# A change to a kernel

A Trainium2 kernel in raw Bass. Each change is traced through the code before it is run; then its result is given, and at the end why.

## The inputs

From the reference program:

~~~python
D_MODEL = 1024
BATCH = 1
SEQ = 512
DEPTH = 1
D_BRANCH = 512
N_BRANCHES = 3
EPS = 1e-6
GMLP_CHUNK = 128
GMLP_GROUPS = 4
GMLP_GDIM = D_BRANCH // GMLP_GROUPS
GLA_HEADS = 4
GLA_DK = D_BRANCH // 2 // GLA_HEADS
GLA_DV = D_BRANCH // GLA_HEADS
GLA_GATE_RANK = 16
GLA_GATE_TAU = 16.0
GLA_CHUNK = 64
DSA_HEADS = 4
DSA_HDIM = D_BRANCH // DSA_HEADS
DSA_IDX_HEADS = 4
DSA_IDX_DIM = 64
DSA_QBLOCK = 128
DSA_TOPK_MAX = 256
N_BUCKETS = 32
MAX_DISTANCE = 128
N_GROUPS = 4
EXPERTS_PER_GROUP = 4
N_EXPERTS = N_GROUPS * EXPERTS_PER_GROUP
D_EXPERT = 256
TOPK_IN_GROUP = 2
IN_SIZES = (
    D_BRANCH, D_BRANCH,
    GLA_HEADS * GLA_DK, GLA_HEADS * GLA_DK,
    GLA_HEADS * GLA_DV, GLA_HEADS * GLA_DV,
    GLA_GATE_RANK,
    DSA_HEADS * DSA_HDIM, DSA_HEADS * DSA_HDIM, DSA_HEADS * DSA_HDIM,
    DSA_IDX_HEADS * DSA_IDX_DIM, DSA_IDX_DIM, DSA_IDX_HEADS,
    N_BRANCHES * D_MODEL,
)
N_IN = sum(IN_SIZES)
N_META = 16
BLOCK_Q = 128
META_PAD = BLOCK_Q - N_META
def setup_inputs(seed=0):
    out = dict(first_inputs(seed))
    for name, value in second_inputs(seed + 1).items():
        if name != "x":
            out[name + "_2"] = value
    return out
def setup_inputs(seed=0):
    import zlib
    import numpy as np
    out = dict(_drawn_inputs(seed))
    spreads = {}
    factors = {'gmlp_ln_g': 4.503,
     'gmlp_ln_b': 22.964,
     'gmlp_b_s': 2.959,
     'gla_b_gate': 6.052,
     'gla_norm_g': 3.163,
     'dsa_qnorm_g': 8.0,
     'dsa_knorm_g': 8.0,
     'b_branch_gate': 4.775,
     'b_group': 51.369,
     'b_router': 44.499,
     'b_forget_2': 4.888,
     'g_ffn2_post_2': 3.684,
     'rel_bias': 4.629}
    for name, (base, spread) in spreads.items():
        noise = np.random.default_rng([zlib.crc32(name.encode()), seed]).standard_normal(out[name].shape)
        drawn = base * np.exp(spread * noise) if base else spread * noise
        out[name] = __import__('jax').numpy.asarray(drawn.astype(out[name].dtype))
    for name, factor in factors.items():
        out[name] = (out[name] * factor).astype(out[name].dtype)
    return out
~~~

## The kernel

This version passes the check below. Parts that the changes do not touch are left out, as marked.

~~~python
from contextlib import ExitStack
import numpy as np
import concourse.bass as bass
from concourse import mybir
F32 = mybir.dt.float32
F32R = mybir.dt.float32r
ALU = mybir.AluOpType
ACT = mybir.ActivationFunctionType
AX = mybir.AxisListType.X
P = 128
D = 1024
SQ_OWN = 3
KT = D // P
SEQ = 512
META = 16
TALL = SEQ + META
NTOK = SEQ // P
DB = 512
BT = DB // P
EPS = 1e-6
RING = 3
CH = 2048
# ... lines 23 to 33 left out
CHUNK = 64
SUB = 16
# ... lines 36 to 50 left out
CONV_ROW = 48
# ... lines 52 to 57 left out
class PsumWalk:
# ... lines 59 to 61 left out
        self.more = 0
    def claim(self):
        if self.g >= SLOTS:
            self.eng.wait_ge(self.free[self.g % SLOTS], self.g // SLOTS + self.more)
        return self.g % SLOTS
    def made(self, ins):
        ins.then_inc(self.ready[self.g % SLOTS], 1)
        self.g += 1
    def arrive(self):
        self.eng.wait_ge(self.ready[self.g % SLOTS], self.g // SLOTS + 1 + self.more)
        return self.g % SLOTS
    def release(self, ins):
        ins.then_inc(self.free[self.g % SLOTS], 1)
        self.g += 1
    def skip(self, n=1):
        self.g += n
    def wait_released(self, g):
        self.eng.wait_ge(self.free[g % SLOTS], g // SLOTS + 1 + self.more)
    def wait_made(self, g):
        self.eng.wait_ge(self.ready[g % SLOTS], g // SLOTS + 1 + self.more)
class Link:
    def __init__(self, eng, sem):
        self.eng, self.sem, self.n, self.more = eng, sem, 0, 0
    def mark(self, ins):
        self.n += 1
        ins.then_inc(self.sem, 1)
        return self.n
    def wait(self, n=None):
        self.eng.wait_ge(self.sem, (self.n if n is None else n) + self.more)
    def __call__(self, ins):
        self.mark(ins)
        self.wait()
def token_groups(T):
    return (P, T // P) if T <= 512 else (T // 6, 6)
def halves(T):
    return [(0, T)] if T <= 512 else [(0, T // 2), (T // 2, T // 2)]
def build(nc, a, one_hot, out):
    with ExitStack() as ctx:
        BASE = 1280
        names = {}
        def at(name, off, shape, dt=F32):
            names[name] = off
            return nc.alloc_sbuf_tensor_at(name, [P] + list(shape), dt, offset=off)
        def sem(name):
# ... lines 106 to 114 stand in the diff
        HH_AT = B
        HH = at("HH", B, [KT, TALL], F32R); B += KT * TALL * 4
        HL_AT = B
        HL = at("HL", B, [KT, TALL], F32R); B += KT * TALL * 4
        ident = at("ident", B, [P]); B += 512
        ones = at("ones", B, [P]); B += 512
        tri = at("tri", B, [P]); B += 512
        outside = at("outside", B, [P]); B += 512
        C1 = at("C1", B, [P]); B += 512
# ... lines 124 to 129 stand in the diff
        c_act = at("c_act", B, [KT]); B += 32
        iw = at("iw", B, [NTOK, 4]); B += 64
        b_fox = at("b_fox", B, [8]); B += 32
        relb = at("relb", B, [4]); B += 32
        eps = at("eps", B, [8]); B += 32
        gain1 = at("gain1", B, [KT]); B += 32
        gain2 = at("gain2", B, [KT]); B += 32
        tri2 = at("tri2", B, [CHUNK]); B += 256
        nmax = at("nmax", B, [32]); B += 128
        den = at("den", B, [32]); B += 128
        rden = at("rden", B, [32]); B += 128
        stats = at("stats", B, [NTOK, 6]); B += 96
        mv = at("mv", B, [NTOK, 2]); B += 32
        rstd = at("rstd", B, [NTOK]); B += 32
        ebl = at("ebl", B, [2, 8]); B += 64
        b_route = at("b_route", B, [32]); B += 128
        rsc = at("rsc", B, [32]); B += 128
        A0 = B
        room = nc.sbuf_usable_end - A0
        def ar(name, off, shape, dt=F32):
            assert off + int(np.prod(shape)) * 4 <= room, (name, off, room)
            return at(name, A0 + off, shape, dt)
        def hf(name, off, shape, dt=F32):
            assert off + int(np.prod(shape)) * 4 <= 3 * KT * TALL * 4
            return at(name, HF_OFF + off, shape, dt)
# ... lines 155 to 219 left out
        XSH = hf("XSH", 0, [NTOK, KT, P], F32R)
        XSL = hf("XSL", 16384, [NTOK, KT, P], F32R)
# ... lines 222 to 226 left out
        YSH = hf("YSH", KT * TALL * 4, [NTOK, D], F32R)
        YSL = [ar(f"YSL{j}", off, [D], F32R) for j, off in enumerate((36864, 65536, 73216, 49152))]
# ... lines 229 to 231 left out
        rt = ar("rt", 69952, [16, NTOK, 4])
        rp = ar("rp", 70976, [NTOK, 16])
        cmb = ar("cmb", 71232, [NTOK, 16])
        wtab = ar("wtab", 71488, [NTOK * 16])
        rq = ar("rq", 71744, [8, 24])
# ... lines 237 to 261 stand in the diff
        free = [sem(f"psum_free{s}") for s in range(SLOTS)]
        w_in_sem = [sem(f"chunk_landed{s}") for s in range(RING)]
        hi_done = sem("chunk_hi_done")
        split = sem("chunk_split")
        begun = sem("chunk_begun")
# ... lines 267 to 295 left out
        r_ready = sem("residual_tile_ready")
        lg_ready = sem("logits_ready")
        p_ready = sem("probs_ready")
        pn_ready = sem("probs_normed")
        gla_dve = sem("gla_factors_ready")
# ... lines 301 to 306 stand in the diff
        yl_ready = sem("y_lo_ready")
        merged_ready = sem("merged_ready")
        moe_act = sem("swiglu_act_ready")
        area_free = sem("projection_tiles_taken")
        h2_ready = sem("h2_tile_ready")
# ... lines 312 to 344 left out
        MOD_TILE = 13
        MOD_PE = (1, 3, 5)
        MODS_AT = [2] + [1] * 14 + [0] * 2
        SMALL_TILE = 24
        n_p1, n_m1, n_wo = len(P1), 18, 4
# ... lines 350 to 356 stand in the diff
        def mod_dve(n):
            return n - sum(m < n for m in MOD_PE)
        def mod_slot(n):
            if n < MOD1:
                x = (n + 2) % 4
                return (mod_more[:, x - 2] if x >= 2 else mod_raw[:, x]), mod_in[x], 16 * (n // 4 + 1)
            return mod_raw[:, n % 2], mod_in[n % 2], 16 * (n // 2 - 1)
        @block.sync
        def _(sp):
            count = [0, 0]
# ... lines 367 to 373 stand in the diff
            def cols(name, c0):
                load(wk(name)[:, :, c0:c0 + 256], KT, 256)
            def load_mod(n):
                if 4 <= n < MOD1 and n - 4 not in MOD_PE:
# ... lines 378 to 385 left out
            def row(name, r, n, tile, src=None):
                s = src if src is not None else a[name].rearrange("a (r n) -> (a r) n", n=P)
# ... lines 388 to 405 left out
            sp.dma_start(meta_sb[0:META, :], a["meta_tokens_2"]).then_inc(oh_in, 16)
# ... lines 407 to 414 left out
            sp.dma_start(b_route[:, 0:4], a["b_group"][0:1, :].to_broadcast([P, 4])).then_inc(small_in, 16)
            sp.dma_start(b_route[:, 4:20], a["b_router"][0:1, :].to_broadcast([P, 16])).then_inc(small_in, 16)
# ... lines 417 to 437 left out
            sp.dma_start(ln_rows[:, 0, :], a["gmlp_ln_g"][0:1, :].to_broadcast([P, DB])).then_inc(gm_in, 16)
            sp.dma_start(ln_rows[:, 1, :], a["gmlp_ln_b"][0:1, :].to_broadcast([P, DB])).then_inc(gm_in, 16)
            sp.dma_start(bs_rows[:, :, :], a["gmlp_b_s"].rearrange("a g t -> a (g t)").to_broadcast([P, 4 * P])
                         .rearrange("p (g t) -> p g t", g=4)).then_inc(gm_in, 16)
            def merge_loads(w_gate, gate0, w_up, n_br):
                for mq in range(2):
                    c0 = count[0]
# ... lines 445 to 455 left out
            def swiglu_loads(gate, up, down, units):
                load(gate(0), KT, 256)
                load(up(0), KT, 256)
                c0 = count[0]
# ... lines 460 to 521 left out
        def _(pool):
            pool.memset(ident[:, :], 0.0).then_inc(consts, 1)
            pool.memset(ones[:, :], 1.0).then_inc(consts, 1)
            pool.memset(outside[:, :], 0.0).then_inc(consts, 1)
# ... lines 526 to 534 left out
            def split_chunk(c, s, more=0):
                pool.wait_ge(hi_done, c + 1 + more * RING)
                pool.tensor_tensor(w_lo[:, s, :], w_raw[:, s, :], w_hi[:, s, :].bitcast(F32), ALU.subtract).then_inc(split, 1)
# ... lines 538 to 556 left out
        def _(pe):
            W = PsumWalk(pe, ready, free)
            mm = nc.tensor.matmul
            cur = {"c": 0, "more": 0}
            def begin_chunk():
                c = cur["c"]
                pe.wait_ge(split, c + 1 + cur["more"])
# ... lines 564 to 566 left out
            def product(o, l, r, **k):
                ins = mm(o, l, r, **k)
                if cur["fresh"]:
                    ins.then_inc(begun, 1)
# ... lines 571 to 579 left out
            def fm_chunk(nk, mt, rh, rl_, T):
# ... lines 581 to 583 left out
                for m in range(mt):
                    s = W.claim()
                    for k in range(nk):
                        cs = slice(P * m, P * m + P)
# ... lines 588 to 607 left out
            def spread_rms(c0, T):
                G, J = token_groups(T)
                s = W.claim()
                for j in range(J):
                    bank, col = (0, G * j) if T <= 512 else (j // 3, G * (j % 3))
# ... lines 613 to 615 left out
            def sum_squares(T, sq, last=KT - 1):
                G, J = token_groups(T)
# ... lines 618 to 748 left out
            def attention(combos, logits, keys, pr, pT, values, o):
                N = len(combos)
                for n in range(N + 3):
                    if n < N:
                        s = W.claim()
                        W.made(logits(s, *combos[n]))
                    if 0 <= n - 2 < N:
                        i, h = combos[n - 2]
                        att["n"] += 1
                        pe.wait_ge(pn_ready, att["n"])
                        s = W.claim()
                        for c0, kt, kn in keys(i):
                            bank, col = (0, P * kt) if kt < 4 else (1, 0)
                            ins = nc.tensor.transpose(PS[0:kn, s, bank, col:col + P], pr[:, (n - 2) % 3, c0:c0 + kn], ident[:, :])
                        att[n - 2] = W.g
                        W.made(ins)
                    if 0 <= n - 3 < N:
                        i, h = combos[n - 3]
                        W.wait_released(att[n - 3])
                        s = W.claim()
                        ks = keys(i)
                        for x, (c0, kt, kn) in enumerate(ks):
                            ins = mm(o(s, h), values(kt, kn, h), pT[0:kn, (n - 3) % 2, kt, :], start=x == 0, stop=x == len(ks) - 1)
                        W.made(ins)
# ... lines 773 to 784 left out
            for j in range(2):
                pe.wait_ge(gla_dve, j + 1)
                for hh in range(2):
                    s = W.claim()
                    hp = slice(64 * hh, 64 * hh + 64)
# ... lines 790 to 811 left out
            for h in range(4):
                s = W.claim()
                j, hp = h // 2, slice(64 * (h % 2), 64 * (h % 2) + 64)
# ... lines 815 to 826 left out
            def merge(n_br, yh, yl, t0_):
                rh_, rl_ = h_operands(t0_, SEQ)
                for mq in range(2):
                    c0, g0 = cur["c"], W.g
# ... lines 831 to 971 left out
            def swiglu(units, T, t0_):
# ... lines 973 to 977 left out
                def down(n, par, more=0):
                    pe.wait_ge(moe_act, base + n + 1 + more)
                    fm_chunk(2, KT, lambda k: ah[:, par, k, 0:T], lambda k: al[:, par, k, 0:T], T)
                up()
                c0, g0 = cur["c"], W.g
# ... lines 983 to 1002 left out
            tok5 = [(META + P * t, P) for t in range(NTOK)] + [(0, META)]
            full, real = h_operands(0, TALL), h_operands(META, SEQ)
            for n_p, (kind, c0) in enumerate(P2):
                if n_p == FORGET_AT:
                    s = W.claim()
                    for k in range(KT):
# ... lines 1009 to 1044 stand in the diff
            norm(SEQ)
            await_h(now=False)
            swiglu(FF_UNITS, SEQ, 0)
            norm(SEQ)
            pe.wait_ge(r_done, 1)
            for t in range(NTOK):
                for half in range(2):
                    s = W.claim()
                    for k in range(4):
                        ins = nc.tensor.transpose(PS[:, s, 0, P * k:P * k + P],
                                                  R[:, 4 * half + k, META + P * t:META + P * t + P], ident[:, :])
                    W.made(ins)
            assert cur["c"] == NCHUNK
        @block.scalar
        def _(act):
# ... lines 1060 to 1063 left out
            def ps(s, T=SEQ):
                return PS[:, s, 0, 0:T] if T <= 512 else PS[:, s, 0:2, 0:T // 2]
            def sv(ap, T):
                return ap if T <= 512 else ap.rearrange("p (b n) -> p b n", b=2)
            def evac(out_, func=ACT.Copy, src=None, **k):
                s = W.arrive()
                W.release(af(out_, ps(s) if src is None else src(s), func, **k))
            def root(T):
                G, J = token_groups(T)
                s = W.arrive()
                W.release(af(rsc[0:G, 0:J], PS[0:G, s, 0, 0:J], ACT.Sqrt, scale=1.0 / D, bias=eps[0:G, 0:1]))
            def norm(T, src, shift=None, split=True, tiles=True):
                for k in range(KT):
# ... lines 1077 to 1081 left out
                    af(Hf[:, k, 0:T], src(k), ACT.Square).then_inc(sq_ready, 1)
# ... lines 1083 to 1086 left out
            def shift_and_split(T, shift=None):
                for k in range(KT):
# ... lines 1089 to 1095 left out
                    af(HH[:, k, 0:T], Hf[:, k, 0:T], ACT.Copy).then_inc(hh_ready, 1)
            hi = {"c": 0, "rounds": 0}
            def next_hi():
# ... lines 1099 to 1102 left out
                act.wait_ge(w_in_sem[c % RING], 16 * (c // RING + 1) + rounds * 16)
                if c >= RING:
                    act.wait_ge(begun, c - 1 + rounds * RING)
                af(w_hi[:, c % RING, :], w_raw[:, c % RING, :], ACT.Copy).then_inc(hi_done, 1)
# ... lines 1107 to 1143 left out
            for n, (_, c0) in enumerate(P1):
                if n == n_p1 - 1:
                    evac(wsT[:, :, :], src=lambda s: PS[:, s, 0, :].rearrange("p (g t) -> p g t", g=4))
                    act.wait_ge(var_ready, 1)
                    af(rstd[:, :], mv[:, :, 1], ACT.Sqrt, bias=eps[:, 0:1]).then_inc(std_ready, 1)
# ... lines 1149 to 1165 left out
            def attention(combos, width, lg, pr, scale, pT, keys, dst, o):
                N = len(combos)
                for n in range(N + 3):
                    if n < N:
                        i, h = combos[n]
                        W.skip(1)
                        n_["lg"] += 1
                        act.wait_ge(lg_ready, n_["lg"])
                        w, c = width(i), n % 32
                        af(pr[:, n % 3, 0:w], lg[:, n % 2, 0:w], ACT.Exp, bias=nmax[:, c:c + 1], scale=scale,
                           accum_out=den[:, c:c + 1]).then_inc(p_ready, 1)
                    if 0 <= n - 2 < N:
                        i, h = combos[n - 2]
                        s = W.arrive()
                        par = (n - 2) % 2
                        if keys:
                            L.mark(af(pT[0:META, par, 4, :], PS[0:META, s, 1, 0:P], ACT.Copy))
                        W.release(af(pT[:, par, 0:i + 1, :], PS[:, s, 0, 0:(i + 1) * P].rearrange("p (k t) -> p k t", t=P), ACT.Copy))
                    if 0 <= n - 3 < N:
                        i, h = combos[n - 3]
                        s = W.arrive()
                        W.release(af(dst(i, h), o(s, h), ACT.Copy))
# ... lines 1188 to 1202 left out
            L.wait()
            for j in range(2):
                L.mark(af((t0, t1)[j][:, :], (t0, t1)[j][:, :], ACT.Exp, scale=-1.0))
            L.wait()
            for j in range(2):
                af((t0, t1)[j][:, :], (t0, t1)[j][:, :], ACT.Ln, bias=eps[:, 1:2]).then_inc(gla_act, 1)
            seq = 0
            for j in range(2):
                for _ in range(7):
# ... lines 1212 to 1219 left out
                    af(bb, bb, ACT.Exp, scale=1.0 / 16).then_inc(gla_act, 1)
# ... lines 1221 to 1224 left out
            af(ebl[:, :, :], ebl[:, :, :], ACT.Exp, scale=1.0 / 16).then_inc(gla_act, 1)
            W.skip(7)
            for h in range(4):
                evac(og[:, h, :].rearrange("p (c b t) -> p b c t", b=2, t=CHUNK),
                     src=lambda s: PS[:, s, :, 0:SEQ // 2].rearrange("p b (c t) -> p b c t", t=CHUNK))
            head_norms(4)
            def merge(srcs, yh, sg_, n_br, bias):
                n_["ysrc"] += 1
                act.wait_ge(y_src, n_["ysrc"])
                for n, y in enumerate(srcs):
                    af(yh[:, n, :], y, ACT.Copy).then_inc(yh_ready, 1)
                for mq in range(2):
# ... lines 1237 to 1248 left out
                    c0 = hi["c"]
# ... lines 1250 to 1261 left out
            def merged_split():
                n_["merged"] += 1
                act.wait_ge(merged_ready, n_["merged"])
                for k in range(KT):
                    af(HH[:, k, 0:SEQ], Hf[:, k, 0:SEQ], ACT.Copy).then_inc(hh_ready, 1)
# ... lines 1267 to 1280 left out
            for k in range(KT):
# ... lines 1282 to 1286 left out
                af(Hf[:, k, 0:SEQ], Hf[:, k, 0:SEQ], ACT.Identity, bias=modc[:, 24 + k:25 + k]).then_inc(h2_ready, 1)
            def expert_hi(c):
                x = c % M_SLOTS
                act.wait_ge(m_landed[x], 32 * (c // M_SLOTS + 1))
                af(m_hi[x][:, :], m_raw[x][:, :], ACT.Copy).then_inc(m_hi_done, 1)
            evac(rrow[0:20, :], src=lambda s: PS[0:20, s, 0, :])
            for t in range(NTOK):
# ... lines 1294 to 1297 left out
                af(TMH[:, t, :, :].rearrange("p k (m a) -> p m a k", a=16),
                   PS[:, s, :, :].rearrange("p b (m a k) -> p (b m) a k", a=16, k=KT), ACT.Copy).then_inc(tmh_ready, 1)
# ... lines 1300 to 1302 left out
            for k in range(KT):
# ... lines 1304 to 1309 left out
                if k == 1:
                    act.wait_ge(ex_ready, 1)
                    L(af(rt[:, 0, :, :], rt[:, 0, :, :], ACT.Exp))
                    af(rt[:, 15, :, 0:1], rt[:, 15, :, 0:1], ACT.Exp).then_inc(ex_done, 1)
            act.wait_ge(sched_ready, 1)
            def block_hi(blk):
                j = act.value_load(sched[0:1, 0, blk:blk + 1], min_val=0, max_val=NTOK - 1)
                af(XBH[:, blk % 2, :, :].rearrange("p k n -> p (k n)"),
                   XSH[:, bass.ds(j, 1), :, :].rearrange("p j k n -> p (j k n)"), ACT.Copy).then_inc(xb_hi, 1)
# ... lines 1319 to 1325 left out
            def act_rows(u):
# ... lines 1327 to 1329 left out
                af(m_aT[:, :, :].rearrange("p k n -> p (k n)"), PS[:, 1, u % 2, 0:256], ACT.Copy).then_inc(at_ready, 1)
# ... lines 1331 to 1334 left out
            for n in range(UNITS):
# ... lines 1336 to 1344 left out
                if n % N_GRP == 0 and n // N_GRP >= N_GRP:
                    sorted_y = n // N_GRP - N_GRP
                    act.wait_ge(y_added, sorted_y + N_GRP)
                    af(YSH[:, sorted_y, :], ysort[:, sorted_y, :], ACT.Copy).then_inc(ysh_ready, 1)
            act.wait_ge(y_added, BLOCKS)
            af(YSH[:, NTOK - 1, :], ysort[:, NTOK - 1, :], ACT.Copy).then_inc(ysh_ready, 1)
# ... lines 1351 to 1353 left out
            def swiglu(units, T, last=False):
# ... lines 1355 to 1365 left out
                g0, c0 = W.g, hi["c"]
# ... lines 1367 to 1385 left out
            norm(TALL, lambda k: yacc[:, k, 0:TALL], split=False)
            norm(TALL, every, tiles=False)
            for m in range(4):
# ... lines 1389 to 1391 left out
                W.release(af(sv(pc[:, m, :], TALL), ps(s, TALL), ACT.Copy))
            s = W.arrive()
            W.release(af(fz[0:8, 0, :].rearrange("p (b n) -> p b n", b=2), PS[0:8, s, 0:2, 0:TALL // 2], ACT.Identity,
                         bias=b_fox[0:8, 0:1]))
            W.wait_released(W.g - 1)
            L(af(fz[0:8, 1, :], fz[0:8, 0, :], ACT.Abs))
            L(af(fz[0:8, 1, :], fz[0:8, 1, :], ACT.Exp, scale=-1.0))
            af(fz[0:8, 1, :], fz[0:8, 1, :], ACT.Ln, bias=eps[0:8, 1:2]).then_inc(gla_act, 1)
# ... lines 1400 to 1408 stand in the diff
            for m in range(4):
# ... lines 1410 to 1429 stand in the diff
            for _ in range(4):
                next_hi()
            W.skip(8)
            norm(SEQ, y_real, split=False)
            norm(SEQ, real, tiles=False)
            swiglu(FF_UNITS, SEQ, last=True)
            norm(SEQ, y_real, split=False)
            for t in range(NTOK):
                for half in range(2):
                    s = W.arrive()
                    ins = af(o_tok[:, t, 512 * half:512 * half + 512], ps(s), ACT.Copy)
# ... lines 1441 to 1444 left out
        def _(dve):
# ... lines 1446 to 1448 left out
            tt, ts, stt = v_.tensor_tensor, v_.tensor_scalar, v_.scalar_tensor_tensor
            n_ = {"r": 0, "hh": 0, "mod": 0, "hn": 0, "sq": 0, "p": 0, "y": 0}
            def ps(s, T=SEQ):
                return PS[:, s, 0, 0:T] if T <= 512 else PS[:, s, 0:2, 0:T // 2]
            def sv(ap, T):
                return ap if T <= 512 else ap.rearrange("p (b n) -> p b n", b=2)
            def h_lo(T):
                for k in range(KT):
                    n_["hh"] += 1
                    dve.wait_ge(hh_ready, n_["hh"])
                    tt(HL[:, k, 0:T], Hf[:, k, 0:T], HH[:, k, 0:T].bitcast(F32), ALU.subtract).then_inc(hl_ready, 1)
# ... lines 1460 to 1469 left out
            def norm(T, src, gain, post=None, split=True):
                G, J = token_groups(T)
# ... lines 1472 to 1474 left out
                v_.reciprocal(rsc[0:G, 0:J], rsc[0:G, 0:J]).then_inc(rs_ready, 1)
                apply_rms(T, src, gain, post, split)
            def apply_rms(T, src, gain, post=None, split=True):
# ... lines 1478 to 1486 left out
                if post is not None:
                    L.wait()
                    W.wait_released(W.g - 1)
                    for k in range(KT):
                        n_["r"] += 1
                        tt(post(k), post(k), Hf[:, k, 0:T], ALU.add).then_inc(r_ready, 1)
# ... lines 1493 to 1495 left out
            def mod_products():
# ... lines 1497 to 1507 left out
                stt(o, raw[:, KT - 1, :], c_act[:, KT - 1:KT], o, ALU.mult, ALU.add).then_inc(macc_ready, 1)
# ... lines 1509 to 1553 left out
            v_.reciprocal(rsc[:, 0:NTOK], rsc[:, 0:NTOK]).then_inc(rs_ready, 1)
# ... lines 1555 to 1560 left out
            for n, (kind, _) in enumerate(P1):
# ... lines 1562 to 1564 left out
                if n == n_p1 - 1:
# ... lines 1566 to 1570 left out
                    L.wait()
# ... lines 1572 to 1576 left out
                    tt(wsT[:, :, :], wsT[:, :, :], tri[:, :].unsqueeze(1).to_broadcast([P, 4, P]), ALU.mult).then_inc(wsT_ready, 1)
# ... lines 1578 to 1582 left out
                    L.wait()
                    for t in range(NTOK):
                        L.mark(tt(v[:, t, :], v[:, t, :], ln_rows[:, 0, :], ALU.mult))
                    L.wait()
# ... lines 1587 to 1592 left out
                if n == 0:
                    for x in range(12):
# ... lines 1595 to 1598 left out
                        src = relu_s[:, x % 2, 0:w]
# ... lines 1600 to 1626 left out
            L.wait()
            dve.sem_inc(gmlp_done, 1)
            def head_norms(items):
                for x, (src, gain, before, after) in enumerate(items):
                    if before:
                        before()
                    tt(sqh[:, x, :], src, src, ALU.mult).then_inc(hsq_ready, 1)
# ... lines 1634 to 1636 left out
                v_.reciprocal(rsc[:, 0:c], rsc[:, 0:c]).then_inc(rs_ready, 1)
# ... lines 1638 to 1643 left out
            kn = V1["dsa_knorm_g"]
            head_norms([(dq[:, h, :], eps[:, 2:3], None, None) for h in range(4)] +
                       [(dk[:, h, :], C1[:, kn:kn + 1], None, None) for h in range(4)])
            def attention(combos, logits, pr, scale, width):
                N = len(combos)
                for n in range(N + 3):
                    if n < N:
                        i, h = combos[n]
                        c = n % 32
                        logits(n % 2, i, h, nmax[:, c:c + 1])
                        ts(nmax[:, c:c + 1], nmax[:, c:c + 1], -scale, None, ALU.mult).then_inc(lg_ready, 1)
                    if 0 <= n - 1 < N:
                        i, h = combos[n - 1]
                        c = (n - 1) % 32
                        n_["p"] += 1
                        dve.wait_ge(p_ready, n_["p"])
                        L(v_.reciprocal(rden[:, c:c + 1], den[:, c:c + 1]))
                        p = pr[:, (n - 1) % 3, 0:width(i)]
                        ts(p, p, rden[:, c:c + 1], None, ALU.mult).then_inc(pn_ready, 1)
                    if 0 <= n - 2 < N:
                        W.skip(1)
                    if 0 <= n - 3 < N:
                        W.skip(1)
# ... lines 1667 to 1695 left out
            for j in range(2):
                Bj = Bc[:, j, :]
                for x in range(8):
# ... lines 1699 to 1716 left out
                    if x >= 1:
# ... lines 1718 to 1724 left out
                        elif y == 2:
                            for q in range(4):
                                cs = slice(SUB * q, SUB * q + SUB)
                                L.mark(tt(chunks(Kp[:, q, :])[:, :, cs], chunks(gk[:, j, :])[:, :, cs], chunks(b)[:, :, cs], ALU.mult))
                        else:
                            q = y - 3
                            cs = slice(SUB * q, CHUNK)
# ... lines 1732 to 1836 left out
            tot, incl, off = rq[:, 1, 0:4], rq[:, 2, 0:4], rq[:, 3, 0:4]
# ... lines 1838 to 1847 left out
            for t in range(NTOK):
                ts(perm[:, t, :], iota[:, :], rt[:, 6, t, 0:1], None, ALU.is_equal).then_inc(perm_ready, 1)
# ... lines 1850 to 1875 left out
            def expert_lo(n):
# ... lines 1877 to 1879 left out
                tt(m_lo[x][:, :], m_raw[x][:, :], m_hi[x][:, :].bitcast(F32), ALU.subtract).then_inc(m_lo_dve, 1)
# ... lines 1881 to 1915 left out
            L.wait()
# ... lines 1917 to 1929 left out
            def add_block(blk):
                dve.wait_ge(m_used, chunk_c(N_GRP * blk + N_GRP - 1) + 1)
                y = ysort[:, bass.ds(blocks[blk], 1), :].rearrange("p j n -> p (j n)")
                tt(y, y, PS[:, 2 + blk % 2, :, :].rearrange("p b n -> p (b n)"), ALU.add).then_inc(y_added, 1)
            def sorted_lo(j):
                dve.wait_ge(ysh_ready, j + 1)
                tt(YSL[j][:, :], ysort[:, j, :], YSH[:, j, :].bitcast(F32), ALU.subtract).then_inc(ysl_ready, 1)
# ... lines 1937 to 1962 left out
            def swiglu(units, T):
                for k in range(KT):
                    L.mark(v_.memset(yacc[:, k, 0:T], 0.0))
                L.wait()
# ... lines 1967 to 2005 left out
            L.mark(ts(gain1[:, :], C2[:, 8:16], 0.5, None, ALU.mult))
            L.mark(ts(gain2[:, :], C2[:, 40:48], 0.5, None, ALU.mult))
            L.wait()
            every = lambda k: R[:, k, 0:TALL]
            real = lambda k: R[:, k, META:TALL]
            norm(TALL, every, c2(0))
            swiglu(FF_UNITS, TALL)
            norm(TALL, lambda k: yacc[:, k, 0:TALL], lambda k: gain1[:, k:k + 1], post=every)
# ... lines 2014 to 2024 stand in the diff
                W.wait_released(W.g - 5)
                W.release(tt(sv(pc[:, m, :], TALL), ps(s, TALL), sv(pc[:, m, :], TALL), ALU.mult))
                W.wait_released(W.g - 1)
                for j in range(3):
                    src, w = pc[:, m, META - 2 + j:META - 2 + j + SEQ], C2[:, CONV_ROW + 4 * j + m:CONV_ROW + 4 * j + m + 1]
                    if j == 0:
# ... lines 2031 to 2057 stand in the diff
                s = W.arrive()
                W.release(v_.tensor_copy(yacc[:, m, 0:SEQ], ps(s)))
            for b in range(1, 5):
                W.wait_released(W.g - b)
            norm(SEQ, lambda k: yacc[:, k, 0:SEQ], c2(3), post=real)
# ... lines 2063 to 2090 left out
~~~

## The check

Each version is built for the chip and then run in the instruction-level simulator with its race detector on. The run must end, and the outputs must be finite and agree with the reference within bounds. A version can fail by a data race, a semaphore race, a deadlock, NaN or inf, wrong values, a read of memory that it has not written, or a refusal by the build. The simulator fills memory that was never written with NaN and refuses most reads of bytes that still belong to an earlier tile.

## Change 1, to the kernel above

~~~diff
--- before.py
+++ after.py
@@ -106,9 +106,9 @@
             return ctx.enter_context(nc.semaphore(name))
         PS = ctx.enter_context(nc.psum_tensor("PS", [P, SLOTS, 2, 512], F32))
         B = BASE
-        w_raw = at("w_raw", B, [RING, CH]); B += RING * CH * 4
+        w_raw = at("w_raw", B, [RING, CH])
+        w_lo = at("w_lo", B, [RING, CH], F32R); B += RING * CH * 4
         w_hi = at("w_hi", B, [RING, CH], F32R); B += RING * CH * 4
-        w_lo = at("w_lo", B, [RING, CH], F32R); B += RING * CH * 4
         R = at("R", B, [KT, TALL]); B += KT * TALL * 4
         HF_OFF = B
         Hf = at("Hf", B, [KT, TALL]); B += KT * TALL * 4
@@ -124,6 +124,9 @@
         C2 = at("C2", B, [P]); B += 512
         modc = at("modc", B, [48]); B += 192
         w_route = at("w_route", B, [KT, 20]); B += 640
+        identR = at("identR", B, [P], F32R); B += 512
+        outR = at("outR", B, [P], F32R); B += 512
+        selF = at("selF", B, [8], F32R); B += 32
         w_forget = at("w_forget", B, [KT, 8]); B += 256
         w_gate2 = at("w_gate2", B, [256]); B += 1024
         rs = at("rs", B, [TALL]); B += TALL * 4
@@ -237,25 +240,31 @@
         sched = ar("sched", 72512, [3, 8], mybir.dt.int32)
         triS = ar("triS", 72704, [P])
         m_raw, m_lo, m_hi = [], [], []
-        for x, off in enumerate([BASE + 16384 * q for q in range(4)] + [A0 + 49152, A0 + 16384]):
+        for x, off in enumerate([BASE + 16384 * q for q in range(3)] + [A0 + 81920, A0 + 49152, A0 + 16384]):
             m_raw.append(at(f"m_raw{x}", off, [CH]))
             m_lo.append(at(f"m_lo{x}", off, [CH], F32R))
             m_hi.append(at(f"m_hi{x}", off + 8192, [CH], F32R))
-        q2 = ar("q2", 0, [4, SEQ])
-        k2 = ar("k2", 8192, [4, TALL])
-        v2 = ar("v2", 16640, [5, DB])
-        pc = ar("pc", 26880, [4, TALL])
-        yc2 = ar("yc2", 35328, [4, SEQ])
-        negF = ar("negF", 43520, [TALL])
-        fz = ar("fz", 45632, [2, TALL])
-        ya2 = ar("ya2", 49856, [4, SEQ])
-        lg2 = ar("lg2", 58048, [2, TALL])
-        pr2 = ar("pr2", 62272, [3, TALL])
-        pT2 = ar("pT2", 68608, [2, 5, P])
-        YH2 = ar("YH2", 0, [8, SEQ], F32R)
-        YL2 = ar("YL2", 16384, [8, SEQ], F32R)
-        sg2 = ar("sg2", 58048, [4, SEQ])
-        mt2 = ar("mt2", 66240, [2, SEQ])
+        yc2 = ar("yc2", 0, [4, SEQ])
+        ya2 = ar("ya2", 8192, [4, SEQ])
+        kh = ar("kh", 16384, [4, TALL], F32R)
+        kl = ar("kl", 24832, [4, TALL], F32R)
+        qh = ar("qh", 33280, [4, SEQ], F32R)
+        ql = ar("ql", 41472, [4, SEQ], F32R)
+        vh = ar("vh", 49664, [5, DB], F32R)
+        vl = ar("vl", 59904, [5, DB], F32R)
+        PTh = [ar("PT0h", 70144, [2, 2, 256], F32R), ar("PT1h", 78336, [2, 4, 256], F32R)]
+        PTl = [ar("PT0l", 74240, [2, 2, 256], F32R), ar("PT1l", 86528, [2, 4, 256], F32R)]
+        PMl = ar("PMl", 94720, [2, 2, 256], F32R)
+        pr2 = hf("pr2", 0, [3, 2, TALL])
+        PMh = hf("PMh", 12672, [2, 2, 256], F32R)
+        FS = ar("FS", 98816, [TALL], F32R)
+        negF = ar("negF", 78336, [TALL])
+        fz = ar("fz", 80448, [2, TALL])
+        pc = ar("pc", 86528, [4, TALL])
+        YH2 = ar("YH2", 16384, [8, SEQ], F32R)
+        YL2 = ar("YL2", 32768, [8, SEQ], F32R)
+        sg2 = ar("sg2", 49664, [4, SEQ])
+        mt2 = ar("mt2", 57856, [2, SEQ])
         o_tok = ar("o_tok", 0, [NTOK, D])
         dist_dram = nc.dram_tensor("dist_dram", (4, 640), F32, kind="Internal").ap()
         ready = [sem(f"psum_ready{s}") for s in range(SLOTS)]
@@ -301,6 +310,10 @@
         gla_act = sem("exp_done")
         exp_arg = sem("exp_argument_ready")
         negF_ready = sem("forget_sums_ready")
+        kqv_hi = sem("kqv_hi_ready")
+        max_ready = sem("fox_row_max_ready")
+        pn2_ready = sem("fox_probs_normed")
+        pth_ready = sem("fox_probs_transposed_hi")
         inner_done = sem("gla_inner_done")
         y_src = sem("y_ready")
         yh_ready = sem("y_hi_ready")
@@ -350,7 +363,8 @@
         n_ff, n_p2, n_m2 = 3 * FF_UNITS, 12, 12
         P2 = [("fm", CC2), ("fm", CC2 + 256), ("fm", CI2), ("fm", CI2 + 256), ("fm", CB2), ("fm", CB2 + 256),
               ("fm", K2), ("fm", K2 + 256), ("fm", Q2), ("fm", Q2 + 256), ("tm", V2), ("tm", V2 + 256)]
-        FORGET_AT, SPREAD_AT = 2, 4
+        FORGET_AT = 2
+        FOX = [(m, i) for m in range(4) for i in range(NTOK)]
         NCHUNK = n_p1 + n_m1 + n_wo + n_ff + n_p2 + n_m2 + n_wo + n_ff
         BEFORE_MOE = n_p1 + n_m1 + n_wo
         block = ctx.enter_context(nc.Block())
@@ -367,7 +381,7 @@
             def load(src, shape_k, n, more=0):
                 c = count[0]
                 if c >= RING:
-                    sp.wait_ge(split, c - RING + 1 + more)
+                    sp.wait_ge(begun, c - RING + 2 + more)
                 dst = w_raw[:, c % RING, :].rearrange("p (k n) -> p k n", k=shape_k)
                 sp.dma_start(dst, src).then_inc(w_in_sem[c % RING], 16)
                 count[0] += 1
@@ -1009,36 +1023,88 @@
                         for b, (x0, n) in enumerate(halves(TALL)):
                             ins = mm(PS[0:8, s, b, 0:n], w_forget[:, k, :], Hf[:, k, x0:x0 + n], start=k == 0, stop=k == KT - 1)
                     W.made(ins)
-                if n_p == SPREAD_AT:
-                    pe.wait_ge(negF_ready, 1)
-                    for h in range(8):
-                        s = W.claim()
-                        for b, (x0, n) in enumerate(halves(TALL)):
-                            ins = mm(PS[:, s, b, 0:n], ident[0:8, h:h + 1].to_broadcast([8, P]), negF[0:8, x0:x0 + n],
-                                     start=True, stop=True)
-                        W.made(ins)
                 if kind == "tm":
                     tm_chunk(tok5)
                 elif c0 in (CB2, CB2 + 256, Q2, Q2 + 256):
                     fm_chunk(KT, 2, *real, SEQ)
                 else:
                     fm_chunk(KT, 2, *full, TALL)
-            def fox_logits(s, i, h):
-                b = 64 * (h % 2)
+            def fox_logits(m, i):
                 n_all = META + P * (i + 1)
-                for bank, c0, n in ((0, 0, min(512, n_all)), (1, 512, n_all - 512)):
-                    if n > 0:
-                        ins = mm(PS[:, s, bank, 0:n], q2[b:b + 64, h // 2, P * i:P * i + P], k2[b:b + 64, h // 2, c0:c0 + n],
-                                 start=True, stop=True)
-                return ins
-            combos2 = [(i, h) for i in range(NTOK) for h in range(8)]
+                rows = slice(P * i, P * i + P)
+                if i < NTOK - 1:
+                    s = W.claim()
+                    outs = [PS[:, s, 0, :], PS[:, s, 1, :]]
+                else:
+                    outs = []
+                    for e in range(2):
+                        outs.append(PS[:, W.claim(), :, :].rearrange("p b n -> p (b n)"))
+                        W.g += 1
+                    W.g -= 2
+                cols = [slice(0, min(512, n_all))] + ([slice(512, n_all)] if n_all > 512 else [])
+                for n, (q_, k_) in enumerate(((qh, kh), (qh, kl), (ql, kh), (None, None))):
+                    for cs in cols:
+                        for e in range(2):
+                            hp = slice(64 * e, 64 * e + 64)
+                            if n < 3:
+                                mm(outs[e][:, cs], q_[hp, m, rows], k_[hp, m, cs], start=n == 0, stop=False, skip_group_check=True)
+                            else:
+                                h = 2 * m + e
+                                mm(outs[e][:, cs], selF[hp, h:h + 1].to_broadcast([64, P]), FS[hp, cs], start=False, stop=False,
+                                   skip_group_check=True)
+                d0 = META + P * i
+                last = []
+                for e in range(2):
+                    for cs in cols:
+                        c0 = max(cs.start, d0)
+                        ins = mm(outs[e][:, c0:cs.stop], identR[:, :], outR[:, c0 - d0:cs.stop - d0], start=False, stop=True,
+                                 skip_group_check=True)
+                    if i == NTOK - 1:
+                        W.made(ins)
+                if i < NTOK - 1:
+                    W.made(ins)
+            def fox_transposes(x):
+                m, i = FOX[x]
+                pe.wait_ge(pn2_ready, x + 1)
+                for part in range(1 if i < NTOK - 1 else 2):
+                    s = W.claim()
+                    for e in range(2) if i < NTOK - 1 else (part,):
+                        src = pr2[:, x % 3, e, :]
+                        for j in range(i + 1):
+                            b = e if i < NTOK - 1 else 0
+                            nc.tensor.transpose(PS[:, s, b, P * j:P * j + P], src[:, META + P * j:META + P * j + P], ident[:, :])
+                        b, c0 = (e, P * (i + 1)) if i < NTOK - 1 else (1, 0)
+                        ins = nc.tensor.transpose(PS[0:META, s, b, c0:c0 + P], src[:, 0:META], ident[:, :])
+                    W.made(ins)
+                tgroup[x] = W.g - 1
+            def fox_values(x):
+                m, i = FOX[x]
+                hf_ = i // 2
+                W.wait_released(tgroup[x])
+                s = W.claim()
+                for e in range(2):
+                    vs = slice(64 * (2 * m + e), 64 * (2 * m + e) + 64)
+                    o = PS[0:64, s, e, :]
+                    for j in [4] + list(range(2 * hf_ + 2)):
+                        q0 = P if j == 2 * hf_ + 1 else 0
+                        if j == 4:
+                            ph_, pl_, kp = PMh[0:META, hf_, e, :], PMl[0:META, hf_, e, :], slice(0, META)
+                        else:
+                            ph_, pl_, kp = PTh[hf_][:, e, j, q0:256], PTl[hf_][:, e, j, q0:256], slice(0, P)
+                        for n, (l, r) in enumerate(((vh, ph_), (vl, ph_), (vh, pl_))):
+                            ins = mm(o[:, q0:256], l[kp, j, vs], r, start=j == 4 and n == 0, stop=j == 2 * hf_ + 1 and n == 2,
+                                     skip_group_check=True)
+                W.made(ins)
+            tgroup = {}
             W.wait_released(W.g - 1)
-            W.wait_released(W.g - 2)
-            W.wait_released(W.g - 3)
-            W.wait_released(W.g - 4)
-            attention(combos2, fox_logits, lambda i: [(0, 4, META)] + [(META + P * j, j, P) for j in range(i + 1)],
-                      pr2, pT2, lambda kt, kn, h: v2[0:kn, kt, 64 * h:64 * h + 64],
-                      lambda s, h: PS[64 * (h % 2):64 * (h % 2) + 64, s, 0, 0:P])
+            pe.wait_ge(negF_ready, 1)
+            for n in range(len(FOX) + 4):
+                if n < len(FOX):
+                    fox_logits(*FOX[n])
+                if 0 <= n - 2 < len(FOX):
+                    fox_transposes(n - 2)
+                if 0 <= n - 4 < len(FOX) and FOX[n - 4][1] % 2 == 1:
+                    fox_values(n - 4)
             merge(2, YH2, YL2, META)
             out_projection()
             norm(SEQ)
@@ -1400,9 +1466,6 @@
             for _ in range(2):
                 next_hi()
                 W.skip(2)
-            for h in range(8):
-                s = W.arrive()
-                W.release(af(sv(Hf[:, h, :], TALL), ps(s, TALL), ACT.Copy))
             for _ in range(2):
                 next_hi()
                 W.skip(2)
@@ -1410,20 +1473,59 @@
                 if m % 2 == 0:
                     next_hi()
                 s = W.arrive()
-                W.release(af(sv(k2[:, m, :], TALL), ps(s, TALL), ACT.Copy))
+                W.skip(1)
+                af(sv(kh[:, m, :], TALL), ps(s, TALL), ACT.Copy).then_inc(kqv_hi, 1)
             for m in range(4):
                 if m % 2 == 0:
                     next_hi()
-                evac(q2[:, m, :])
+                s = W.arrive()
+                W.skip(1)
+                af(qh[:, m, :], ps(s), ACT.Copy).then_inc(kqv_hi, 1)
             for c0 in (0, 256):
                 next_hi()
                 for t in range(5):
                     n = P if t < 4 else META
-                    evac(v2[0:n, t, c0:c0 + 256], src=lambda s: PS[0:n, s, 0, 0:256])
-            combos2 = [(i, h) for i in range(NTOK) for h in range(8)]
-            attention(combos2, lambda i: META + P * (i + 1), lg2, pr2, 0.125, pT2, True,
-                      lambda i, h: ya2[64 * (h % 2):64 * (h % 2) + 64, h // 2, P * i:P * i + P],
-                      lambda s, h: PS[64 * (h % 2):64 * (h % 2) + 64, s, 0, 0:P])
+                    s = W.arrive()
+                    W.skip(1)
+                    af(vh[0:n, t, c0:c0 + 256], PS[0:n, s, 0, 0:256], ACT.Copy).then_inc(kqv_hi, 1)
+            def fox_exp(x):
+                m, i = FOX[x]
+                n_all = META + P * (i + 1)
+                act.wait_ge(max_ready, x + 1)
+                for e in range(2):
+                    if e == 0 or i == NTOK - 1:
+                        s = W.arrive()
+                    src = PS[:, s, e, 0:n_all] if i < NTOK - 1 else PS[:, s, :, :].rearrange("p b n -> p (b n)")[:, 0:n_all]
+                    c = 2 * x + e
+                    ins = af(pr2[:, x % 3, e, 0:n_all], src, ACT.Exp, bias=nmax[:, c:c + 1], scale=0.125, accum_out=den[:, c:c + 1])
+                    if e == 1 or i == NTOK - 1:
+                        W.release(ins)
+            def fox_hi(x):
+                m, i = FOX[x]
+                hf_, q = i // 2, slice(P * (i % 2), P * (i % 2) + P)
+                for part in range(1 if i < NTOK - 1 else 2):
+                    s = W.arrive()
+                    W.skip(1)
+                    if i < NTOK - 1:
+                        af(PTh[hf_][:, :, 0:i + 1, q], PS[:, s, :, 0:P * (i + 1)].rearrange("p e (j q) -> p e j q", q=P), ACT.Copy)
+                        ins = af(PMh[0:META, hf_, :, q], PS[0:META, s, :, P * (i + 1):P * (i + 2)], ACT.Copy)
+                    else:
+                        af(PTh[hf_][:, part, :, q], PS[:, s, 0, :].rearrange("p (j q) -> p j q", q=P), ACT.Copy)
+                        ins = af(PMh[0:META, hf_, part, q], PS[0:META, s, 1, 0:P], ACT.Copy)
+                    ins.then_inc(pth_ready, 1)
+            def fox_out(x):
+                m, i = FOX[x]
+                q = slice(256 * (i // 2), 256 * (i // 2) + 256)
+                s = W.arrive()
+                af(ya2[0:64, m, q], PS[0:64, s, 0, 0:256], ACT.Copy)
+                W.release(af(ya2[64:128, m, q], PS[0:64, s, 1, 0:256], ACT.Copy))
+            for n in range(len(FOX) + 4):
+                if n < len(FOX):
+                    fox_exp(n)
+                if 0 <= n - 2 < len(FOX):
+                    fox_hi(n - 2)
+                if 0 <= n - 4 < len(FOX) and FOX[n - 4][1] % 2 == 1:
+                    fox_out(n - 4)
             n_["yl"] += 8
             merge([ya2[:, k, :] for k in range(4)] + [yc2[:, k, :] for k in range(4)], YH2, sg2, 2, None)
             merged_split()
@@ -2014,11 +2116,22 @@
             norm(TALL, every, c2(2))
             W.skip(4)
             W.skip(1)
+            L.mark(ts(FS[:, :], ones[:, 0:1].to_broadcast([P, TALL]), 0.0, None, ALU.mult))
+            L.mark(ts(selF[:, :], ones[:, 0:8], 0.0, None, ALU.mult))
+            L.mark(v_.tensor_copy(identR[:, :], ident[:, :]))
+            L.mark(v_.tensor_copy(outR[:, :], outside[:, :]))
+            L.wait()
+            for b in range(4):
+                L.mark(v_.tensor_copy(selF[32 * b:32 * b + 8, :], ident[32 * b:32 * b + 8, 32 * b:32 * b + 8]))
             dve.wait_ge(gla_act, 2 + seq + 1 + 1)
             L(stt(fz[0:8, 1, :], fz[0:8, 0, :], 0.0, fz[0:8, 1, :], ALU.min, ALU.subtract))
             L(v_.memset(fz[0:8, 0, :], 1.0))
             L(v_.tensor_tensor_scan(negF[0:8, :], fz[0:8, 0, :], fz[0:8, 1, :], 0.0, ALU.mult, ALU.subtract))
             L(ts(negF[0:8, :], negF[0:8, :], float(8), None, ALU.mult))
+            L.mark(v_.tensor_copy(FS[0:8, :], negF[0:8, :]))
+            L(v_.tensor_copy(FS[64:72, :], negF[0:8, :]))
+            L.mark(tt(FS[32:40, :], negF[0:8, :], FS[0:8, :].bitcast(F32), ALU.subtract))
+            L(tt(FS[96:104, :], negF[0:8, :], FS[0:8, :].bitcast(F32), ALU.subtract))
             dve.sem_inc(negF_ready, 1)
             for m in range(4):
                 s = W.arrive()
@@ -2031,27 +2144,85 @@
                         L(ts(yc2[:, m, :], src, w, None, ALU.mult))
                     else:
                         L(stt(yc2[:, m, :], src, w, yc2[:, m, :], ALU.mult, ALU.add))
-            f0 = W.g
-            W.skip(8)
             for m in range(4):
                 s = W.arrive()
                 W.release(tt(yc2[:, m, :], ps(s), yc2[:, m, :], ALU.mult))
-            W.skip(4 + 4 + 10)
-            def fox_logits(par, i, h, top):
-                s = W.arrive()
-                row = lg2[:, par, :]
-                d0 = META + P * i
-                n0 = min(512, d0 + P)
-                if d0 + P > n0:
-                    L.mark(tt(row[:, 512:TALL], PS[:, s, 1, 0:TALL - 512], Hf[:, h, 512:TALL], ALU.add))
-                W.release(tt(row[:, 0:n0], PS[:, s, 0, 0:n0], Hf[:, h, 0:n0], ALU.add))
-                W.wait_released(W.g - 1)
-                L(tt(row[:, d0:d0 + P], row[:, d0:d0 + P], outside[:, :], ALU.add))
-                L(v_.tensor_reduce(top, row[:, 0:d0 + P], AX, ALU.max))
-            for b in range(1, 9):
-                W.wait_released(f0 + 8 - b)
-            combos2 = [(i, h) for i in range(NTOK) for h in range(8)]
-            attention(combos2, fox_logits, pr2, 0.125, lambda i: META + P * (i + 1))
+            kqv = 0
+            for m in range(4):
+                kqv += 1
+                s = W.arrive()
+                dve.wait_ge(kqv_hi, kqv)
+                W.release(tt(sv(kl[:, m, :], TALL), ps(s, TALL), sv(kh[:, m, :].bitcast(F32), TALL), ALU.subtract))
+            for m in range(4):
+                kqv += 1
+                s = W.arrive()
+                dve.wait_ge(kqv_hi, kqv)
+                W.release(tt(ql[:, m, :], ps(s), qh[:, m, :].bitcast(F32), ALU.subtract))
+            for c0 in (0, 256):
+                for t in range(5):
+                    n = P if t < 4 else META
+                    kqv += 1
+                    s = W.arrive()
+                    dve.wait_ge(kqv_hi, kqv)
+                    W.release(tt(vl[0:n, t, c0:c0 + 256], PS[0:n, s, 0, 0:256], vh[0:n, t, c0:c0 + 256].bitcast(F32), ALU.subtract))
+            logit_groups, fox_parts = {}, {"n": 0}
+            def fox_max(x):
+                m, i = FOX[x]
+                n_all = META + P * (i + 1)
+                top = nmax[:, 2 * x:2 * x + 2]
+                if i < NTOK - 1:
+                    s = W.arrive()
+                    W.skip(1)
+                    L(v_.tensor_reduce(top.unsqueeze(2), PS[:, s, :, 0:n_all], AX, ALU.max))
+                else:
+                    for e in range(2):
+                        s = W.arrive()
+                        W.skip(1)
+                        L(v_.tensor_reduce(top[:, e:e + 1], PS[:, s, :, :].rearrange("p b n -> p (b n)")[:, 0:n_all], AX, ALU.max))
+                logit_groups[x] = W.g - 1
+                ts(top, top, -0.125, None, ALU.mult).then_inc(max_ready, 1)
+            def fox_scale(x):
+                m, i = FOX[x]
+                W.wait_released(logit_groups[x])
+                c = 2 * x
+                L(v_.reciprocal(rden[:, c:c + 2], den[:, c:c + 2]))
+                for e in range(2):
+                    p = pr2[:, x % 3, e, 0:META + P * (i + 1)]
+                    ins = ts(p, p, rden[:, c + e:c + e + 1], None, ALU.mult)
+                ins.then_inc(pn2_ready, 1)
+            def fox_lo(x, g):
+                m, i = FOX[x]
+                hf_, q = i // 2, slice(P * (i % 2), P * (i % 2) + P)
+                after = W.g
+                W.g = g
+                for part in range(1 if i < NTOK - 1 else 2):
+                    s = W.arrive()
+                    fox_parts["n"] += 1
+                    dve.wait_ge(pth_ready, fox_parts["n"])
+                    if i < NTOK - 1:
+                        tt(PTl[hf_][:, :, 0:i + 1, q], PS[:, s, :, 0:P * (i + 1)].rearrange("p e (j q) -> p e j q", q=P),
+                           PTh[hf_][:, :, 0:i + 1, q].bitcast(F32), ALU.subtract)
+                        ins = tt(PMl[0:META, hf_, :, q], PS[0:META, s, :, P * (i + 1):P * (i + 2)],
+                                 PMh[0:META, hf_, :, q].bitcast(F32), ALU.subtract)
+                    else:
+                        tt(PTl[hf_][:, part, :, q], PS[:, s, 0, :].rearrange("p (j q) -> p j q", q=P),
+                           PTh[hf_][:, part, :, q].bitcast(F32), ALU.subtract)
+                        ins = tt(PMl[0:META, hf_, part, q], PS[0:META, s, 1, 0:P], PMh[0:META, hf_, part, q].bitcast(F32), ALU.subtract)
+                    W.release(ins)
+                W.g = max(W.g, after)
+            t_at = {}
+            for n in range(len(FOX) + 4):
+                if n < len(FOX):
+                    fox_max(n)
+                if 0 <= n - 1 < len(FOX):
+                    fox_scale(n - 1)
+                if 0 <= n - 2 < len(FOX):
+                    t_at[n - 2] = W.g
+                    W.skip(1 if FOX[n - 2][1] < NTOK - 1 else 2)
+                if 0 <= n - 3 < len(FOX):
+                    fox_lo(n - 3, t_at[n - 3])
+                if 0 <= n - 4 < len(FOX) and FOX[n - 4][1] % 2 == 1:
+                    W.skip(1)
             W.wait_released(W.g - 1)
             merge([ya2[:, k, :] for k in range(4)] + [yc2[:, k, :] for k in range(4)], YH2, YL2, sg2, mt2, 2)
             for m in range(KT):
~~~

### Trace

1. Hunks in order.
 - `w_lo` moves onto `w_raw`'s bytes.
 - `identR`, `outR`, `selF` are added before `w_forget`.
 - `m_raw` slot 3 moves to A0+81920, and the second-layer arena is laid out anew.
 - Four semaphores are added (`kqv_hi`, `max_ready`, `pn2_ready`, `pth_ready`), and `FOX` replaces `SPREAD_AT`.
 - `load` waits on `begun` instead of `split`.
 - PE: the spread groups go; new logits, transposes and values.
 - ACT: k, q, v become high parts; new exp, hi, out.
 - DVE: `FS`/`selF` setup, low parts, max/scale/lo.

2. Ring aliasing. Pool computes `w_lo = w_raw - w_hi` in place. Is chunk c loaded over a `w_lo` that PE still reads? `load` waits `begun >= c - RING + 2`, that is c-1. For c=3 this is 2: the first product of chunk 1 has completed. The Trainium skill's tensor-engine page says matmuls start and complete in program order, so chunk 0's products are done. ACT uses the same count for `w_hi`: `act.wait_ge(begun, c - 1 + rounds * RING)`. Pool's write precedes PE through `split`. ACT's read precedes Pool through `hi_done`. The data order holds.

3. Can `begun` stall the sync queue? A load of chunk c now waits for chunk c-2 to begin, later than before. If PE needed for chunk c-2 something queued behind that load, it would hang. The interleaving of `load_mod` and row loads is left out, so this stays a residual risk without a printed cycle.

4. Space. 1280+49152+4·16896 = 118016. Six 512-byte tiles give 121088. `modc`, `w_route` give 121920; the new tiles 1056, 122976. `w_forget`, `w_gate2`, `rs` give 126368. The small tiles 1376 give A0=127744. `FS` ends at 98816+2112=100928, absolute 228672. The old A0 was 151264, and `YSL` reached 73216+4096=77312, so the passing build proves a usable end of at least 228576. That is 96 bytes short of proof. The physical partition is 229376, which would leave 704 bytes. The exact `sbuf_usable_end` is not printed, so no refusal is established.

5. Expert slots: three of 16384 fill exactly the 49152-byte ring; slot 3 ends at 98304, below `FS`. Old arena tiles stop near 78112 if the end is 229376, so slot 3 lands on fresh room. The gates of the expert loads against ring use are left out.

6. Arena overlaps. `negF` and `fz` (78336–84672) lie in `PT1h`; `pc` (86528–94976) lies in `PT1l` and 256 bytes of `PMl`. DVE finishes `negF` before `negF_ready`, PE waits for that, and `PT1h` is written only after transposes. `pc` is last read by the conv operations, each closed by `L(...)`, before any `fox_lo`. `pr2` ends at 12672 and `PMh` at 16768, inside `Hf`'s 16896, so `HH` survives for the merge. The forget product's read of `Hf` precedes the logits on PE, hence the first exp.

7. P2 group counts. PE: 4, 1, 4, 4, 4, 4, 10. ACT: 4 `pc`, 1 `fz`, skips 2·2 and 2·2, then 4, 4, 10. DVE: skips 4+1, 4 conv, 4 gate, then 4, 4, 10. Equal once the eight spread groups go from all three. ACT's `W.skip(1)` leaves each release to DVE, which waits `kqv_hi` before reading the same slot. PE's `W.wait_released(W.g - 1)` needs the last `vl` release; the four old waits collapse to one because DVE now makes those releases in FIFO order.

8. Forget term. `selF` holds ones at rows 32b+h, column h. `FS` holds high rows at 0 and 64, low rows at 32 and 96, zero elsewhere. For e=1, rows 64:128 pick 64+h and 96+h: high plus low of head h. The zero fill has `L.wait()` before the row copies, and both copies finish at an `L(...)` before the subtractions. Inputs of each subtraction start in one quadrant.

9. Logit shapes. i=0: 144 columns, one bank per e. i=3: 528 columns, `cols` 0:512 and 512:528, two slots. Mask: d0=400, pieces `outR` 0:112 and 112:128. Each bank gets one starting matmul (`n == 0`), and the two row halves write different banks. Claim advances g twice, subtracts 2, then two `made` calls restore it. The accumulation order is sound.

10. Fox slots, relative g: L0 0, L1 1, L2 2, T0 3, L3 4–5, T1 6, L4 7, T2 8, L5 9, T3 10–11, V1 12, L6 13, T4 14, L7 15–16, T5 17, V3 18. L3 needs exp0 and exp1. L4 needs lo(0), done at DVE n=3 after max3, for which L3 is already made. V1 needs g8, released by lo(2) at DVE n=5 after max5 with L5 made. T4 needs g10, lo(3) at n=6, L6 already made. g16 needs V1, released by ACT's `fox_out(1)` at n=5. Four x's take 12 groups, a multiple of 4, so the pattern repeats. At the end V15 is last on all three engines. No cycle appears.

11. DVE's rewind: `W.g = g`, release, `W.g = max(W.g, after)`. `t_at` is taken before the skip, so lo(3) visits 10 and 11. `fox_parts` counts five per m, as does ACT's `pth_ready`.

12. Buffer reuse. exp(3) overwrites `pr2` slot 0; ACT at n=2 has already arrived on T0, so the transposes are complete. hi(4) at n=6 overwrites `PT0h` after `fox_out(1)` at n=5 arrived on V1. lo(4) waits the matching `pth_ready`, so it is ordered too. Scale waits for the exp release before writing `pr2`; max precedes ACT through `max_ready`.

13. Values. Half 0 reads j=4, j=0 (256 wide), j=1 from 128. Half 1 reads j=3 from 128 only. i=2 wrote j 0–2 in the left half, i=3 j 0–3 in the right, so no unwritten byte is read. `start` covers all 256 columns of bank e. `vh` row 4 is read on 0:16 only.

14. Merge. `YH2` covers `kh`/`kl`, `YL2` covers `ql`, `sg2` covers `vh`. DVE's `W.wait_released(W.g - 1)` before the merge means V15 was evacuated, so PE's reads are over. `nmax` index 2x+1 reaches 31 of 32.

15. Weighing. No printed fault remains. The riskiest new access is the load over the shared `w_raw`/`w_lo`, closed by `sp.wait_ge(begun, c - RING + 2 + more)`. Unseen load order and the close arena end leave moderate doubt. The forecast is a pass.

Verdict before the run: it passes the check (chance of passing: 75 in 100).

### Result

The version passed the check. It also gave the right result on a Trainium2 chip.

## Why change 1 passed

A near version read memory that it had not written, or went out of bounds:

~~~text
RuntimeError: Attempt to read data for sbuf tensor selF_66 (id: 23) accessed memory that's potentially conflicting with
  - selF_zero_67 (line 104, 
~~~

From that version to this one:

~~~diff
--- before.py
+++ after.py
@@ -127,6 +127,5 @@
         identR = at("identR", B, [P], F32R); B += 512
         outR = at("outR", B, [P], F32R); B += 512
-        selF = at("selF", B, [8], F32R)
-        selF_zero = at("selF_zero", B, [8]); B += 32
+        selF = at("selF", B, [8], F32R); B += 32
         w_forget = at("w_forget", B, [KT, 8]); B += 256
         w_gate2 = at("w_gate2", B, [256]); B += 1024
@@ -260,5 +259,4 @@
         PMh = hf("PMh", 12672, [2, 2, 256], F32R)
         FS = ar("FS", 98816, [TALL], F32R)
-        FS_zero = ar("FS_zero", 98816, [TALL])
         negF = ar("negF", 78336, [TALL])
         fz = ar("fz", 80448, [2, TALL])
@@ -2119,6 +2117,6 @@
             W.skip(4)
             W.skip(1)
-            L.mark(v_.memset(FS_zero[:, :], 0.0))
-            L.mark(v_.memset(selF_zero[:, :], 0.0))
+            L.mark(ts(FS[:, :], ones[:, 0:1].to_broadcast([P, TALL]), 0.0, None, ALU.mult))
+            L.mark(ts(selF[:, :], ones[:, 0:8], 0.0, None, ALU.mult))
             L.mark(v_.tensor_copy(identR[:, :], ident[:, :]))
             L.mark(v_.tensor_copy(outR[:, :], outside[:, :]))
~~~

The tightest place is the zero filling of `selF` and `FS`. Only eight rows per quadrant of `selF` are copied afterwards. For `FS` those rows are 0, 32, 64 and 96 plus seven. PE nevertheless reads 64 rows, `selF[hp, h:h + 1]` against `FS[hp, cs]`. Rows 8 to 31 of each quadrant rest on the fill alone.

Here `ts(selF[:, :], ones[:, 0:8], 0.0, None, ALU.mult)` and its `FS` twin write all rows under the names PE reads. `L.wait()` then precedes the row copies.

The near version filled the same bytes as `selF_zero` and `FS_zero`. Its message reports a read of `selF` over bytes held by `selF_zero`. So the deciding rule, from the message, is that bytes belong to the tensor name that last wrote them. `FS` likely had the same fault, but the message does not reach it. The near version's bytes would be zero either way; no chip run of it is shown.

Another new alias, `w_raw`/`w_lo`, meets the rule: Pool writes the whole slot as `w_lo` before PE reads it, and the next load rewrites `w_raw`. Its reuse order is held by `sp.wait_ge(begun, c - RING + 2 + more)`.

The trace in hindsight. The forecast was right. Step 8 came nearest: it closed the order of the zero fill with `L.wait()`, but did not ask under which name the zeros are written.

Step 9, "Claim advances g twice": `claim` leaves g alone; the explicit `W.g += 1` advances it.

Step 14, "`YL2` covers `ql`": `YL2` spans 32768–49152, so it takes `kl`'s last 512 bytes, all of `qh`, and `ql` except its last 512. "`sg2` covers `vh`": it covers 8192 of 10240 bytes; `mt2` takes the rest. The ordering conclusion stands.

Step 7, "because DVE now makes those releases in FIFO order": the old releases of the `v2` groups were made by ACT, through `evac`, which is one in-order queue as well, so FIFO order is not what changed. That one wait suffices still holds.

Steps 3, 4 and 5 rested on left-out load order, an unprinted arena end and unseen expert gates; the run settles that space sufficed and no hang arose.

To carry over. When two tensor names are placed on the same bytes, check that every byte read through one name was last written through that name, including rows that only a zero fill covers.
